# A change to a kernel

A Trainium2 kernel in raw Bass. Each change is traced through the code before it is run; then its result is given, and at the end why.

## The inputs

From the reference program:

~~~python
D_MODEL = 1024
BATCH = 1
SEQ = 1024
DEPTH = 2
N_MIXERS = 2
N_ATTN_LAYERS = (DEPTH + 1) // 2
N_MLSTM_LAYERS = DEPTH // 2
ATTN_HEADS = 16
ATTN_HEAD_DIM = D_MODEL // ATTN_HEADS
DILATION_PATTERNS = ((128, 1), (512, 4), (2048, 16))
N_GROUPS = len(DILATION_PATTERNS)
ATTN_GROUP_WIDTH = ATTN_HEADS * ATTN_HEAD_DIM
ATTN_IN_WIDTH = 3 * N_GROUPS * ATTN_GROUP_WIDTH
REL_BUCKETS = 32
REL_MAX_DISTANCE = 2048
MLSTM_HEADS = 4
MLSTM_V_DIM = D_MODEL // MLSTM_HEADS
MLSTM_QK_DIM = MLSTM_V_DIM // 2
MLSTM_CHUNK = 64
CONV_WIDTH = 4
MLSTM_QK_WIDTH = 2 * MLSTM_HEADS * MLSTM_QK_DIM
MLSTM_VW = MLSTM_HEADS * MLSTM_V_DIM
MLSTM_IN_WIDTH = MLSTM_QK_WIDTH + MLSTM_VW + D_MODEL + 2 * MLSTM_HEADS
D_FF = 4 * D_MODEL
EPS = 1e-6
kernel_name = "hybrid_dilated_attn_mlstm_trunk"
_drawn_inputs = setup_inputs
def setup_inputs(seed: int = 0) -> dict:
    key = jax.random.key(seed)
    ks = jax.random.split(key, 20)
    f32 = jnp.float32
    res_scale = (2.0 * DEPTH) ** -0.5
    nrm = lambda k, shape, sc: jax.random.normal(k, shape, f32) * sc
    f_bias = jnp.linspace(3.0, 6.0, MLSTM_HEADS, dtype=f32)
    gate_bias = jnp.concatenate([
        nrm(ks[9], (N_MLSTM_LAYERS, MLSTM_HEADS), 0.1),
        f_bias[None] + nrm(ks[10], (N_MLSTM_LAYERS, MLSTM_HEADS), 0.1)], axis=-1)
    return {
        "x": nrm(ks[0], (BATCH, SEQ, D_MODEL), 1.0),
        "mixer_norm": 1.0 + nrm(ks[1], (DEPTH, D_MODEL), 0.02),
        "mlp_norm": 1.0 + nrm(ks[2], (DEPTH, D_MODEL), 0.02),
        "rel_bias": nrm(ks[3], (REL_BUCKETS, N_GROUPS, ATTN_HEADS), 0.5),
        "attn_w_in": nrm(ks[4], (N_ATTN_LAYERS, D_MODEL, ATTN_IN_WIDTH), D_MODEL ** -0.5),
        "attn_q_gain": 1.0 + nrm(ks[5], (N_ATTN_LAYERS, N_GROUPS, ATTN_HEAD_DIM), 0.02),
        "attn_k_gain": 1.0 + nrm(ks[6], (N_ATTN_LAYERS, N_GROUPS, ATTN_HEAD_DIM), 0.02),
        "attn_w_out": nrm(ks[7], (N_ATTN_LAYERS, ATTN_GROUP_WIDTH, D_MODEL), ATTN_GROUP_WIDTH ** -0.5 * res_scale),
        "mlstm_w_in": nrm(ks[8], (N_MLSTM_LAYERS, D_MODEL, MLSTM_IN_WIDTH), D_MODEL ** -0.5),
        "mlstm_gate_bias": gate_bias,
        "mlstm_conv_w": nrm(ks[11], (N_MLSTM_LAYERS, CONV_WIDTH, MLSTM_QK_WIDTH), CONV_WIDTH ** -0.5),
        "mlstm_conv_b": nrm(ks[12], (N_MLSTM_LAYERS, MLSTM_QK_WIDTH), 0.02),
        "mlstm_out_gain": 1.0 + nrm(ks[13], (N_MLSTM_LAYERS, MLSTM_HEADS, MLSTM_V_DIM), 0.02),
        "mlstm_w_out": nrm(ks[14], (N_MLSTM_LAYERS, MLSTM_VW, D_MODEL), MLSTM_VW ** -0.5 * res_scale),
        "mlp_w_in": nrm(ks[15], (DEPTH, D_MODEL, D_FF), D_MODEL ** -0.5),
        "mlp_w_out": nrm(ks[16], (DEPTH, D_FF, D_MODEL), D_FF ** -0.5 * res_scale),
    }
def setup_inputs(seed=0):
    import zlib
    import numpy as np
    out = dict(_drawn_inputs(seed))
    spreads = {}
    factors = {'mixer_norm': 7.587,
     'mlp_norm': 3.364,
     'attn_q_gain': 8.0,
     'attn_k_gain': 8.0,
     'mlstm_conv_b': 200.0,
     'mlstm_out_gain': 186.36}
    for name, (base, spread) in spreads.items():
        noise = np.random.default_rng([zlib.crc32(name.encode()), seed]).standard_normal(out[name].shape)
        drawn = base * np.exp(spread * noise) if base else spread * noise
        out[name] = __import__('jax').numpy.asarray(drawn.astype(out[name].dtype))
    for name, factor in factors.items():
        out[name] = (out[name] * factor).astype(out[name].dtype)
    return out
~~~

## The kernel

This version passes the check below. Parts that the changes do not touch are left out, as marked.

~~~python
import math
from contextlib import ExitStack, contextmanager
import numpy as np
import concourse.bass as bass
from concourse import mybir
F32 = mybir.dt.float32
F32R = mybir.dt.float32r
ALU = mybir.AluOpType
ACT = mybir.ActivationFunctionType
AX = mybir.AxisListType
P = 128
DM = 1024
SEQ = 1024
KT = DM // P
TT = SEQ // P
HALF = 512
# ... lines 17 to 19 left out
HEADS = 16
HD = DM // HEADS
PAIRS = HEADS // 2
SECTIONS = PAIRS * NG
# ... lines 24 to 48 left out
def split_matmul(pe, out, a_hi, a_lo, b_hi, b_lo, first, last):
    pe.matmul(out, a_hi, b_hi, start=first, stop=False)
    pe.matmul(out, a_hi, b_lo, start=False, stop=False)
    return pe.matmul(out, a_lo, b_hi, start=False, stop=last)
# ... lines 53 to 87 left out
    for st in range(LAST_SUPER + 1):
        for j in range(TT):
            step(st, j)
class AttentionBuffers:
    def __init__(self, nc, ctx):
# ... lines 93 to 97 left out
        self.prob = sb("prob", [P, 2, 2, 2 * P])
        self.x_tiles = [b[:, i, :] for b in (self.v_raw, self.o_g0, self.w_bc) for i in range(2)]
        self.x_tiles += [self.o_g2[:, 0, :], self.prob[:].rearrange("p a h k -> p (a h k)")]
def attention_phase(nc, ones, ident, buffers, total, norm_gain, hT_hi, hT_lo, x_dram, rel_bias, onehot, wqkv, q_gain, k_gain,
                    bias_dram, yT_dram):
    with ExitStack() as ctx:
        sb = lambda n, s, d=F32: ctx.enter_context(nc.sbuf_tensor(n, s, d))
        ps = lambda n, s: ctx.enter_context(nc.psum_tensor(n, s, F32))
# ... lines 106 to 111 left out
        qk_hi = sb("qk_hi", [P, 2, 2, SEQ], F32R)
        qk_lo = sb("qk_lo", [P, 2, 2, SEQ], F32R)
# ... lines 114 to 133 left out
        neg_max = sb("neg_max", [P, 2, 2 * TT])
        stat_rows = sb("stat_rows", [4 * TT, P])
        w_bc, prob = buffers.w_bc, buffers.prob
        v_raw = buffers.v_raw[:].rearrange("p s (u c) -> p s u c", c=P)
        o_raw = [buffers.o_g0, total[:].rearrange("p (o t) -> p o t", o=1), buffers.o_g2]
        v_out = sb("v_out", [P, 2, P])
        x_tiles = buffers.x_tiles
        squares = [total[:]] + [shared[k % 2][:].rearrange("p g x -> p (g x)")[:, 0:SEQ] for k in range(1, KT)]
        compact = sb("compact", [64, NG, 2, 2, 16])
        top = sb("top", [64, 2, 16])
        diff = sb("diff", [64, NG, 2, 16])
        grown = sb("grown", [64, NG, 2, 16])
        part = sb("part", [64, NG, 2, 16])
        den = sb("den", [64, 2, 16])
        share = sb("share", [64, NG, 2, 16])
        ps_qk = [ps(f"ps_qk{i}", [P, HALF]) for i in range(2)]
        ps_t = ps("ps_t", [P, HALF])
        ps_s = [ps(f"ps_s{h}", [P, HALF]) for h in range(2)]
        ps_p = ps("ps_p", [P, HALF])
        ps_o = ps("ps_o", [P, HALF])
        ps_bias = [ps_p, ps_o, ps_s[0]]
        ps_mean = ps_s[1]
        stat_dram = nc.dram_tensor("stat_dram", [NG, 2, 2, SEQ], F32, kind="Internal").ap()
        v_dram = nc.dram_tensor("v_dram", [2, SEQ, P], F32, kind="Internal").ap()
        share_dram = nc.dram_tensor("share_dram", [NG, 2, SEQ], F32, kind="Internal").ap()
        raw_in = [sem(f"raw_in{i}") for i in range(4)]
        gains_in = sem("gains_in")
        bias_in = [sem(f"bias_in{g}") for g in range(NG)]
        w_hi_done, w_lo_done = sem("w_hi_done"), sem("w_lo_done")
        qk_mm, turned = sem("qk_mm"), sem("turned")
        scored, p_turned, pv_done = sem("scored"), sem("p_turned"), sem("pv_done")
        squared, reduced, rs_done, qkn_done = sem("squared"), sem("reduced"), sem("rs_done"), sem("qkn_done")
        var_done = sem("var_done")
        turn_hi, turn_lo = sem("turn_hi"), sem("turn_lo")
        v_kept, v_stored, v_in = sem("v_kept"), [sem(f"v_stored{i}") for i in range(2)], [sem(f"v_in{i}") for i in range(2)]
        v_hi_done, v_lo_done = sem("v_hi_done"), sem("v_lo_done")
        maxed, neg_done, exp_done = sem("maxed"), sem("neg_done"), sem("exp_done")
        p_hi_done, p_lo_done, o_done = sem("p_hi_done"), sem("p_lo_done"), sem("o_done")
        rows_done, rows_out = sem("rows_done"), sem("rows_out")
        compact_in = [sem(f"compact_in{g}") for g in range(2)]
        merge, diff_done, grown_done, share_done = sem("merge"), sem("diff_done"), sem("grown_done"), sem("share_done")
        share_out, wbc_in = sem("share_out"), [sem(f"wbc_in{i}") for i in range(2)]
        y_step, y_out = sem("y_step"), sem("y_out")
        set_done, half_set = sem("set_done"), sem("half_set")
        x_in, norm_in = [sem(f"x_in{k}") for k in range(KT)], sem("norm_in")
        h_hi_done, h_lo_done = sem("h_hi_done"), sem("h_lo_done")
        even_squared, odd_squared, summed = sem("even_squared"), sem("odd_squared"), sem("summed")
        mean_mm, mean_done, root_done = sem("mean_mm"), sem("mean_done"), sem("root_done")
        rel_in, hot_in, filled, zeroed, unit_set = sem("rel_in"), sem("hot_in"), sem("filled"), sem("zeroed"), sem("unit_set")
        bias_mm, bias_copied, bias_out = sem("bias_mm"), sem("bias_copied"), sem("bias_out")
        block = ctx.enter_context(nc.Block())
        def has_unit(st, j, back):
            return TT <= TT * st + j - back < TT * (SECTIONS + 1)
        def unit(st, j, back):
            sec, u = divmod(TT * (st - 1) + j - back, TT)
            return sec, u
        def v_loads(sec):
            return 64 * (sec // NG) + (16, 32, 64)[sec % NG]
        def unit_order(sec, half):
            rows = v_dram[sec % 2, half * HALF:(half + 1) * HALF]
            if sec % NG == 0:
                return [(v_raw[:, sec % 2, 4 * half:4 * half + 4, :], rows.rearrange("(u p) c -> p u c", p=P))]
            if sec % NG == 1:
                dest = v_raw[:, sec % 2].rearrange("p (r n) c -> p r n c", n=2)[:, :, half, :]
                return [(dest, rows.rearrange("(i r) c -> i r c", r=4))]
            src = rows.rearrange("(i u b) c -> b i u c", b=2, u=TT)
            return [(v_raw[64 * b + 32 * half:64 * b + 32 * half + 32, sec % 2], src[b]) for b in range(2)]
        def halves_needed(sec, u):
            if sec % NG == 0:
                return {0: [0], 4: [1]}.get(u, [])
            if sec % NG == 1:
                return {0: [0], 1: [1]}.get(u, [])
# ... lines 206 to 211 stand in the diff
            for n in range(TT):
                sp.dma_start(x_tiles[n], x_dram[n * P:(n + 1) * P, :]).then_inc(x_in[n], 16)
                if n >= 4:
                    sp.wait_ge(w_lo_done, n - 3)
                sp.dma_start(raw[:, n % 4], wqkv[n]).then_inc(raw_in[n % 4], 16)
            sp.dma_start(gains[0:HD, 0, :], q_gain).then_inc(gains_in, 16)
            sp.dma_start(gains[HD:P, 0, :], q_gain).then_inc(gains_in, 16)
            sp.dma_start(gains[0:HD, 1, :], k_gain).then_inc(gains_in, 16)
            sp.dma_start(gains[HD:P, 1, :], k_gain).then_inc(gains_in, 16)
            for n in range(TT, TT + 4):
                sp.wait_ge(w_lo_done, n - 3)
                sp.dma_start(raw[:, n % 4], wqkv[n]).then_inc(raw_in[n % 4], 16)
            sp.dma_start(rel[0:REL_BUCKETS, :], rel_bias.rearrange("b g h -> b (g h)")).then_inc(rel_in, 16)
            sp.wait_ge(summed, KT - 1)
            sp.dma_start(hot, onehot.rearrange("g b x -> b g x")).then_inc(hot_in, 16)
            def step(st, j):
                N = st
                T = TT * N + j
                if 1 <= T <= TT * SECTIONS:
                    sec, t = divmod(T - 1, TT)
                    if sec >= 2 and t == 0:
                        for half in range(2):
                            sp.wait_ge(v_in[half], v_loads(sec - 2))
                    sp.wait_ge(v_kept, T)
                    sp.dma_start(v_dram[sec % 2, t * P:(t + 1) * P, :], v_out[:, t % 2, :]).then_inc(v_stored[t % 2], 16)
                    if t % 4 == 3:
                        if sec == 0:
                            sp.wait_ge(h_lo_done, KT)
                            sp.wait_ge(summed, KT - 1)
                        if sec >= 2:
                            sp.wait_ge(v_lo_done, TT * (sec - 1))
                        for slot in range(2):
                            sp.wait_ge(v_stored[slot], 16 * (T // 2))
                        for dest, src in unit_order(sec, t // 4):
                            sp.dma_start(dest, src).then_inc(v_in[t // 4], 16)
                if TT * st + j + 12 < TT * SECTIONS:
                    sp.wait_ge(w_lo_done, T + 9)
                    sp.dma_start(raw[:, j % 4], wqkv[T + 12]).then_inc(raw_in[j % 4], 16)
                if st == 0 and j == 4:
                    sp.wait_ge(bias_copied, NG)
                    sp.dma_start(bias_dram.rearrange("g h x -> h g x"), vec).then_inc(bias_out, 16)
                if j == (2 if st else 6) and st < SECTIONS:
                    g, pair = st % NG, st // NG
                    if st == 0:
                        sp.wait_ge(bias_out, 16)
                    if st >= NG:
                        sp.wait_ge(neg_done, TT * N - 2 * TT)
                    base = (g * HEADS + 2 * pair) * BIAS_LEN
                    if g < 2:
                        sp.dma_start(bias[g][:], bass.AP(bias_dram.tensor, base, [[1, P], [BIAS_LEN, 2], [1, 2 * P]]))\
                            .then_inc(bias_in[g], 16)
                    else:
                        sp.dma_start(bias[g][0:64], bass.AP(bias_dram.tensor, base, [[1, 64], [BIAS_LEN, 2], [1, P]]))\
                            .then_inc(bias_in[g], 16)
                        sp.dma_start(bias[g][64:P, :, 0:64],
                                     bass.AP(bias_dram.tensor, base + 64, [[1, 64], [BIAS_LEN, 2], [1, 64]]))\
                            .then_inc(bias_in[g], 16)
                if j == 2 and 2 <= st <= SECTIONS + 1 and (st - 2) % NG < 2:
                    g, pair = (st - 2) % NG, (st - 2) // NG
                    rows = 2 * pair + g + 1
                    sp.wait_ge(rows_done, rows)
                    sp.dma_start(stat_dram[g].rearrange("s h (u q) -> (s h u) q", q=P), stat_rows[:]).then_inc(rows_out, 16)
                    sp.wait_ge(rows_out, 16 * rows)
                    for s in range(2):
                        for h in range(2):
                            src = stat_dram[g, s, h]
                            if g == 0:
                                sp.dma_start(compact[:, g, s, h, :], src.rearrange("(p c) -> p c", c=16))\
                                    .then_inc(compact_in[g], 16)
                            else:
                                sp.dma_start(compact[:, g, s, h, :].rearrange("p (r c) -> p r c", r=4),
                                             src.rearrange("(r p c) -> p r c", r=4, c=4)).then_inc(compact_in[g], 16)
# ... lines 284 to 305 left out
        @block.tensor
        def _(pe):
            def step(st, j):
                N = st
                T = TT * N + j
                U = T - TT
                par = st % 2
                def products(ks):
                    if st >= SECTIONS:
                        return
                    if T >= 2 and ks[0] == 0:
                        pe.wait_ge(qkn_done, T - 1)
                        pe.wait_ge(v_kept, T - 1)
                    for k in ks:
                        if T == 0:
                            pe.wait_ge(h_lo_done, k + 1)
                        if j == 0:
                            pe.wait_ge(w_hi_done, TT * N + k + 1)
                            pe.wait_ge(w_lo_done, TT * N + k + 1)
                        mm = split_matmul(pe, ps_qk[j % 2][:, 0:W3],
                                          hT_hi[:, k, j * P:(j + 1) * P], hT_lo[:, k, j * P:(j + 1) * P],
                                          w_hi[:, par, k, :], w_lo[:, par, k, :], k == 0, k == KT - 1)
                    if ks[-1] == KT - 1:
                        mm.then_inc(qk_mm, 1)
                def turn_tiles():
                    rows = j == 1 and 2 <= st <= SECTIONS and (st - 2) % NG < 2
                    tile = 1 <= T <= TT * SECTIONS
                    if not (rows or tile):
                        return
                    if T >= 2:
                        pe.wait_ge(turn_hi, T - 1)
                        pe.wait_ge(turn_lo, T - 1)
                    if tile:
                        if T == 1:
                            pe.wait_ge(unit_set, 2)
                        pe.wait_ge(qkn_done, T)
                        for a in range(2):
                            mm = pe.transpose(ps_t[:, a * P:(a + 1) * P], qkn[:, (j - 1) % 2, a * P:(a + 1) * P], ident[:])
                    if rows:
                        pe.wait_ge(exp_done, U - 1)
                        pe.wait_ge(neg_done, U - 1)
                        mm = pe.transpose(ps_t[0:4 * TT, 3 * P:4 * P], stat[:, (st - 2) % 2, :], ident[:])
                    mm.then_inc(turned, 1)
                def weigh_values():
                    if has_unit(st, j, 2):
                        sec, u = unit(st, j, 2)
                        g = sec % NG
                        whole = TT * sec + u
                        pe.wait_ge(p_hi_done, U - 1)
                        pe.wait_ge(p_lo_done, U - 1)
                        pe.wait_ge(v_hi_done, U - 1)
                        pe.wait_ge(v_lo_done, U - 1)
                        if has_unit(st, j, 3):
                            pe.wait_ge(o_done, U - 2)
                        first = 0 if has_prev(g, u) else 1
                        for b in range(first, 2):
                            slot = (whole - 1 + b) % 3
                            mm = split_matmul(pe, ps_o[:, 0:2 * P], v_hi[:, slot, :], v_lo[:, slot, :],
                                              pT_hi[:, b, :], pT_lo[:, b, :], b == first, b == 1)
                        mm.then_inc(pv_done, 1)
                def turn_probabilities():
                    if has_unit(st, j, 1):
                        sec, u = unit(st, j, 1)
                        g = sec % NG
                        pe.wait_ge(exp_done, U)
                        if has_unit(st, j, 2):
                            pe.wait_ge(p_hi_done, U - 1)
                            pe.wait_ge(p_lo_done, U - 1)
                        for h in range(2):
                            for b in range(0 if has_prev(g, u) else 1, 2):
                                c = (2 * b + h) * P
# ... lines 377 to 399 stand in the diff
                    products(range(KT // 2, KT))
                    turn_tiles()
                elif j == 0 and st >= 1:
                    products(range(KT // 2))
                    turn_tiles()
                    products(range(KT // 2, KT))
                else:
                    products(range(KT))
                    turn_tiles()
                if T == 2:
                    bias_rows()
                weigh_values()
                if j == 0:
                    turn_probabilities()
                    scores()
                else:
                    scores()
                    turn_probabilities()
            def means():
                pe.wait_ge(summed, KT - 1)
                pe.wait_ge(unit_set, 1)
                for t in range(TT):
                    mm = pe.matmul(ps_mean[:, t:t + 1], total[:, t * P:(t + 1) * P], ones[:, 0:1], start=True, stop=True)
                mm.then_inc(mean_mm, 1)
            def bias_rows():
                pe.wait_ge(rel_in, 16)
                pe.wait_ge(hot_in, 16)
                pe.wait_ge(filled, 1)
                for g in range(NG):
                    pe.matmul(ps_bias[g][0:HEADS, 0:BIAS_LEN], rel[:, g * HEADS:(g + 1) * HEADS], hot[:, g, :],
                              start=True, stop=True).then_inc(bias_mm, 1)
            run_supersteps(step)
        @block.scalar
        def _(act):
            def hi_part(n, slot, par, k):
                act.copy(w_hi[:, par, k, :], raw[:, slot, :]).then_inc(w_hi_done, 1)
            act.wait_ge(norm_in, 16)
            for k in range(KT):
                act.wait_ge(x_in[k], 16)
                act.activation(hT_hi[:, k, :], x_tiles[k], ACT.Copy, scale=norm_g[:, k:k + 1]).then_inc(h_hi_done, 1)
                act.wait_ge(raw_in[k % 4], 16 * (k // 4 + 1))
                hi_part(k, k % 4, 0, k)
                if k % 2 == 0:
                    if k >= 3:
                        act.wait_ge(summed, k - 2)
                    act.activation(squares[k], x_tiles[k], ACT.Square).then_inc(even_squared, 1)
            act.wait_ge(set_done, 2)
            def step(st, j):
                N = st
                T = TT * N + j
                U = T - TT
                par = st % 2
                def exponentials():
                    if has_unit(st, j, 1):
                        sec, u = unit(st, j, 1)
                        g, sp_ = sec % NG, sec % 2
                        act.wait_ge(neg_done, U)
                        if has_unit(st, j, 3):
# ... lines 458 to 464 stand in the diff
                def turned_tiles():
                    if 1 <= T <= TT * SECTIONS:
                        act.wait_ge(turned, T)
                        sec, t = divmod(T - 1, TT)
                        g = sec % NG
                        for a in range(2):
                            ins = act.activation(perm_dest(qk_hi[:, sec % 2, a, :], g, t * P, P),
                                                 perm_view(ps_t[:, a * P:(a + 1) * P], g, P), ACT.Copy,
                                                 scale=gains[:, a, g:g + 1])
                        ins.then_inc(turn_hi, 1)
                def outputs():
                    if has_unit(st, j, 2):
                        sec, u = unit(st, j, 2)
                        g = sec % NG
                        act.wait_ge(pv_done, U - 1)
                        if u == 0:
                            pair = sec // NG
                            if g == 0 and pair >= 2:
                                act.wait_ge(y_out, 16 * pair - 16)
                            if g >= 1 and pair >= 1:
                                act.wait_ge(y_step, 5 * pair - 5 + 2 * g)
                        ob = o_raw[g][:, (sec // NG) % 2 if g == 0 else 0, :]
                        act.copy(ob[0:HD, u * P:(u + 1) * P], ps_o[0:HD, 0:P])
                        act.copy(ob[HD:P, u * P:(u + 1) * P], ps_o[HD:P, P:2 * P]).then_inc(o_done, 1)
                def unit_values():
                    if has_unit(st, j, 1):
                        sec, u = unit(st, j, 1)
                        for half in halves_needed(sec, u):
                            act.wait_ge(v_in[half], v_loads(sec))
                        act.copy(v_hi[:, (U - 1) % 3, :], v_raw[:, sec % 2, u, :]).then_inc(v_hi_done, 1)
                def weights():
                    if st + 1 < SECTIONS:
                        if j == 0 and st >= 1:
                            act.wait_ge(qk_mm, TT * N)
                        act.wait_ge(raw_in[j % 4], 32 * N + 16 * (3 + j // 4))
                        hi_part(T, j % 4, (st + 1) % 2, j)
                def squares_and_values():
                    if st < SECTIONS:
                        act.wait_ge(qk_mm, T + 1)
                        if T >= 1:
                            act.wait_ge(reduced, T)
                        act.activation(sq[:], ps_qk[j % 2][:, 0:2 * P], ACT.Square).then_inc(squared, 1)
                        if T >= 2:
                            act.wait_ge(v_stored[j % 2], 16 * (T // 2))
                        if T == 0:
                            act.wait_ge(root_done, 1)
                        act.activation(v_out[:, j % 2, :], ps_qk[j % 2][:, 2 * P:W3], ACT.Copy, scale=r_col[:, j:j + 1])\
                            .then_inc(v_kept, 1)
                def turned_probabilities():
                    if has_unit(st, j, 1):
                        sec, u = unit(st, j, 1)
                        b0 = 0 if has_prev(sec % NG, u) else 1
                        act.wait_ge(p_turned, U)
                        act.copy(pT_hi[:, b0:2, :],
                                 ps_p[:].rearrange("p (b c) -> p b c", b=2)[:, b0:2, :]).then_inc(p_hi_done, 1)
                if st == 0:
                    weights()
                    squares_and_values()
                    turned_tiles()
                    return
                weights()
                exponentials()
                unit_values()
                if j == 3 and st >= 4 and (st - 4) % NG == 0:
                    act.wait_ge(diff_done, (st - 4) // NG + 1)
                    act.activation(grown[:], diff[:], ACT.Exp).then_inc(grown_done, 1)
                if j == 0:
                    turned_tiles()
                    squares_and_values()
                else:
                    squares_and_values()
                    turned_tiles()
                outputs()
                turned_probabilities()
            run_supersteps(step)
        @block.vector
        def _(dve):
            dve.memset(bias[2][64:P, :, 64:P], MASKED).then_inc(set_done, 1)
            dve.memset(rel[REL_BUCKETS:REL_BUCKETS + 1, :], MASKED).then_inc(filled, 1)
            def add_squares(k):
                if k % 2 == 0:
                    dve.wait_ge(even_squared, k // 2 + 1)
                else:
                    dve.wait_ge(odd_squared, k // 2 + 1)
                if k == 1:
                    dve.wait_ge(even_squared, 1)
                else:
                    dve.wait_ge(summed, k - 1)
                dve.tensor_tensor(total[:], total[:], squares[k], ALU.add).then_inc(summed, 1)
            dve.wait_ge(norm_in, 16)
            for k in range(KT):
                dve.wait_ge(h_hi_done, k + 1)
                dve.scalar_tensor_tensor(hT_lo[:, k, :], x_tiles[k], norm_g[:, k:k + 1], hT_hi[:, k, :].bitcast(F32),
                                         ALU.mult, ALU.subtract).then_inc(h_lo_done, 1)
                if k >= 2:
                    add_squares(k - 1)
            add_squares(KT - 1)
            dve.wait_ge(gains_in, 64)
            dve.tensor_scalar(gains[:, 0, :], gains[:, 0, :], HD ** -0.5, None, ALU.mult).then_inc(set_done, 1)
            def means():
                dve.wait_ge(mean_mm, 1)
                dve.tensor_scalar(mean[:], ps_mean[:, 0:TT], 1.0 / DM, EPS, ALU.mult, ALU.add).then_inc(mean_done, 1)
                dve.wait_ge(mean_done, 1)
                dve.tensor_scalar(eps_mean[:], mean[:], EPS, None, ALU.mult).then_inc(mean_done, 1)
                dve.wait_ge(mean_done, 2)
            def bias_rows():
                dve.wait_ge(bias_mm, NG)
                for g in range(NG):
                    dve.tensor_copy(vec[:, g, :], ps_bias[g][0:HEADS, 0:BIAS_LEN]).then_inc(bias_copied, 1)
            def step(st, j):
                N = st
                T = TT * N + j
                U = T - TT
                def maxima():
                    if has_unit(st, j, 1):
                        sec, u = unit(st, j, 1)
                        g, sp_ = sec % NG, sec % 2
                        n = 2 * P if has_prev(g, u) else P
                        if u == 0:
                            per = 16 if g < 2 else 32
                            dve.wait_ge(bias_in[g], per * (sec // NG) + per)
                        dve.wait_ge(scored, U)
                        dve.memset(held[:], 0.0)
# ... lines 588 to 594 stand in the diff
                        dve.tensor_scalar(neg_max[:, sp_, u:2 * TT:TT], stat[:, sp_, u:2 * TT:TT], -1.0, None,
                                          ALU.mult).then_inc(neg_done, 1)
                def turned_tiles():
                    if j == 1 and 2 <= st <= SECTIONS and (st - 2) % NG < 2:
                        if T <= TT * SECTIONS:
                            dve.wait_ge(turn_hi, T)
                        else:
                            dve.wait_ge(turned, T)
                        if st >= 3:
                            dve.wait_ge(rows_out, 16 * (2 * ((st - 2) // NG) + (st - 2) % NG))
                        dve.tensor_copy(stat_rows[:], ps_t[0:4 * TT, 3 * P:4 * P]).then_inc(rows_done, 1)
                    if 1 <= T <= TT * SECTIONS:
                        dve.wait_ge(turn_hi, T)
                        sec, t = divmod(T - 1, TT)
                        g = sec % NG
                        for a in range(2):
                            ins = dve.scalar_tensor_tensor(
                                perm_dest(qk_lo[:, sec % 2, a, :], g, t * P, P),
                                perm_view(ps_t[:, a * P:(a + 1) * P], g, P), gains[:, a, g:g + 1],
                                perm_dest(qk_hi[:, sec % 2, a, :].bitcast(F32), g, t * P, P), ALU.mult, ALU.subtract)
                        ins.then_inc(turn_lo, 1)
                def variances():
                    if st < SECTIONS:
                        dve.wait_ge(squared, T + 1)
                        if T >= 1:
                            dve.wait_ge(var_done, T)
                        dve.tensor_reduce(ss[:], sq[:].rearrange("p (h e) -> p h e", e=HD), AX.X, ALU.add)\
                            .then_inc(reduced, 1)
                        dve.wait_ge(reduced, T + 1)
                        if T >= 1:
                            dve.wait_ge(rs_done, T)
                        if T == 0:
                            means()
                        dve.scalar_tensor_tensor(var[:], ss[:], 1.0 / HD, eps_mean[:, j:j + 1].to_broadcast([P, 4]),
                                                 ALU.mult, ALU.add).then_inc(var_done, 1)
                def turned_probabilities():
                    if has_unit(st, j, 1):
                        sec, u = unit(st, j, 1)
                        b0 = 0 if has_prev(sec % NG, u) else 1
                        dve.wait_ge(p_hi_done, U)
                        dve.tensor_tensor(pT_lo[:, b0:2, :], ps_p[:].rearrange("p (b c) -> p b c", b=2)[:, b0:2, :],
                                          pT_hi[:, b0:2, :].bitcast(F32), ALU.subtract).then_inc(p_lo_done, 1)
                def normalise():
                    if st < SECTIONS:
                        dve.wait_ge(rs_done, T + 1)
                        dve.wait_ge(v_kept, T + 1)
                        if T >= 2:
                            dve.wait_ge(turned, T - 1)
                        dve.tensor_tensor(qkn[:, j % 2, :].rearrange("p (h e) -> p h e", e=HD),
                                          ps_qk[j % 2][:, 0:2 * P].rearrange("p (h e) -> p h e", e=HD),
                                          rs[:].rearrange("p (h o) -> p h o", o=1).to_broadcast([P, 4, HD]), ALU.mult)\
                            .then_inc(qkn_done, 1)
                if st == 0:
                    variances()
                    turned_tiles()
                    normalise()
                    if j == 3:
                        bias_rows()
                    return
                maxima()
                merge_step(st, j)
                if j == 0:
                    turned_tiles()
                    variances()
                else:
                    variances()
                    turned_tiles()
                normalise()
                turned_probabilities()
            def merge_step(st, j):
                if st >= 4 and (st - 4) % NG == 0:
                    pair = (st - 4) // NG
                    base = 10 * pair
                    if j == 1:
                        dve.wait_ge(exp_done, TT * st - TT)
# ... lines 670 to 726 left out
        def _(pool):
# ... lines 728 to 745 left out
            def step(st, j):
                N = st
                T = TT * N + j
                U = T - TT
# ... lines 750 to 752 left out
                if has_unit(st, j, 1):
                    sec, u = unit(st, j, 1)
                    slot = (U - 1) % 3
                    pool.wait_ge(v_hi_done, U)
# ... lines 757 to 767 left out
class WeightStream:
# ... lines 769 to 794 left out
    def block(self, n, k):
        cols = slice(k * P, (k + 1) * P)
        return self.hi[:, n % 2, cols], self.lo[:, n % 2, cols]
    def row(self, n, kk):
        cols = slice(kk * HALF, (kk + 1) * HALF)
        return self.hi[:, n % 2, cols], self.lo[:, n % 2, cols]
CONV = 4
# ... lines 802 to 808 left out
def half_cols(half):
    return slice(half * HALF, (half + 1) * HALF)
# ... lines 811 to 830 left out
def dense_block(nc, name, xT, total, rstd, ones, ident, hT_hi, hT_lo, hid, w_out, yT, yT_dram, y_gain, x_dram,
                w1, w2, mlp_gain, mixer_gain, vo_qk_pieces, make_mixer, out_dram):
    with ExitStack() as ctx:
# ... lines 834 to 892 left out
        ps = [ctx.enter_context(nc.psum_tensor(f"{name}_ps{i}", [P, HALF], F32)) for i in range(8)]
# ... lines 894 to 1032 left out
        def _(dve):
# ... lines 1034 to 1122 left out
            for n in range(QK_PIECES):
# ... lines 1124 to 1126 left out
                for half in range(2):
                    c0 = CONV - 1 + half * HALF
                    key = ("qk", n, half)
                    dve.wait_ge(product, produced(key))
                    dve.tensor_tensor(mix.padded[:, n % 2, c0:c0 + HALF], bank(key)[:], rstd[:, half_cols(half)], ALU.mult)\
# ... lines 1132 to 1160 left out
        def _(pe):
            def means(stage):
# ... lines 1163 to 1167 left out
                if stage == 1:
                    key = ("mean", 1, 2)
                    wait_bank(pe, key)
                    for t in range(TT):
                        mm = pe.matmul(bank(key)[:, t:t + 1], total[:, t * P:(t + 1) * P], ones[:, 0:1], start=True, stop=True)
                    mm.then_inc(product, 1)
            for n in range(KT):
                stream.ready(pe, n)
                for half in range(2):
                    key = ("out", n, half)
                    wait_bank(pe, key)
                    for k in range(KT):
# ... lines 1180 to 1182 left out
                        mm = split_matmul(pe, bank(key)[:], w_hi, w_lo, hid_hi[:, k, half_cols(half)], hid_lo[:, k, half_cols(half)],
                                          k == 0, k == KT - 1)
                    mm.then_inc(product, 1)
            for c in range(FCH):
                for q in range(2 * KT):
# ... lines 1188 to 1190 left out
                    for half in range(2):
                        key = ("mlp", c, q, half)
                        wait_bank(pe, key)
                        for k in range(KT):
# ... lines 1195 to 1199 left out
                            mm = split_matmul(pe, bank(key)[:], w_hi, w_lo, src_hi[:, k, half_cols(half)], src_lo[:, k, half_cols(half)],
                                              k == 0, k == KT - 1)
                        mm.then_inc(product, 1)
# ... lines 1203 to 1206 left out
            for n in range(QK_PIECES):
                stream.ready(pe, MIX0 + n)
                for half in range(2):
                    key = ("qk", n, half)
                    wait_bank(pe, key)
                    for k in range(KT):
# ... lines 1213 to 1215 left out
                        mm = split_matmul(pe, bank(key)[:], w_hi, w_lo, hT_hi[:, k, half_cols(half)], hT_lo[:, k, half_cols(half)],
                                          k == 0, k == KT - 1)
                    mm.then_inc(product, 1)
                if n == 0:
                    means(1)
                if n == 5:
                    pe.wait_ge(g_lo_done, 1)
                    for half in range(2):
                        key = ("gate", half)
                        wait_bank(pe, key)
                        for k in range(KT):
                            mm = split_matmul(pe, bank(key)[0:2 * MH, :], mix.g_hi[:, k, :], mix.g_lo[:, k, :],
                                              hT_hi[:, k, half_cols(half)], hT_lo[:, k, half_cols(half)], k == 0, k == KT - 1)
                        mm.then_inc(product, 1)
# ... lines 1230 to 1232 left out
            for t in range(TT):
                mm = pe.transpose(bank(turned)[:, t * 2 * MH:(t + 1) * 2 * MH], mix.gT[:, t * P:(t + 1) * P],
                                  ident[0:2 * MH, 0:2 * MH])
            mm.then_inc(product, 1)
            for n in range(VO_PIECES):
# ... lines 1238 to 1240 left out
                for kk in range(2):
                    k = 2 * (n % 4) + kk
                    w_hi, w_lo = stream.row(piece, kk)
                    for t in range(TT):
# ... lines 1245 to 1252 left out
                        cols = slice(t * P, (t + 1) * P)
                        mm = split_matmul(pe, ps[t][:], hT_hi[:, k, cols], hT_lo[:, k, cols], w_hi, w_lo, k == 0, k == KT - 1)
                        if k == KT - 1:
                            mm.then_inc(tile_mm, 1)
                if n % 4 != 3:
                    mm.then_inc(product, 1)
def mlstm_cell_phase(nc, ones, ident, gates, gate_bias, qk, v1, og_dram, yT):
    with ExitStack() as ctx:
        sb = lambda n, s, d=F32: ctx.enter_context(nc.sbuf_tensor(f"mc_{n}", s, d))
        psum = lambda n, s: ctx.enter_context(nc.psum_tensor(f"mc_{n}", s, F32))
# ... lines 1263 to 1286 left out
        W = sb("W", [P, MH, P])
# ... lines 1288 to 1299 left out
        ps_s = psum("ps_s", [P, HALF])
# ... lines 1301 to 1310 left out
        E_done, scored, k_turned, W_done, W_turned = sem("E_done"), sem("scored"), sem("k_turned"), sem("W_done"), sem("W_turned")
# ... lines 1312 to 1352 left out
        def _(act):
            act.wait_ge(prep, 2)
            act.activation(size[:], size[:], ACT.Exp, scale=-1.0).then_inc(lut, 1)
# ... lines 1356 to 1359 left out
            act.activation(inter[:], inter[:], ACT.Exp).then_inc(exps, 1)
            act.activation(floor[:], floor[:], ACT.Exp, scale=-1.0).then_inc(exps, 1)
            act.activation(decay[:], decay[:], ACT.Exp).then_inc(exps, 1)
            act.activation(key_w[:], key_w[:], ACT.Exp).then_inc(exps, 1)
            def key_weights(c):
# ... lines 1365 to 1368 left out
                for h in range(MH):
                    act.activation(E[:, c % 2, h, :], a_row[:, c, h, :], ACT.Exp, bias=neg_A[:, c, h:h + 1])\
# ... lines 1371 to 1409 left out
        def _(dve):
            def rows(c):
# ... lines 1412 to 1431 left out
            dve.tensor_copy(flat(b_sum), ps_s[:, 0:CH])
# ... lines 1433 to 1437 left out
            for c in range(CHUNKS):
                rows(c)
# ... lines 1440 to 1460 left out
            def weigh_scores(c):
                dve.wait_ge(scored, c + 1)
# ... lines 1463 to 1465 left out
                dve.tensor_tensor(W[:], ps_s[:].rearrange("p (h s) -> p h s", h=MH), E[:, c % 2], ALU.mult).then_inc(W_done, 1)
# ... lines 1467 to 1531 left out
        def _(pe):
            pe.wait_ge(prep, 4)
            pe.wait_ge(built, 7)
            pe.matmul(ps_s[:, 0:CH], upto[:], flat(log_f), start=True, stop=True).then_inc(cums, 1)
# ... lines 1536 to 1544 left out
            def scores(c):
                cols = slice(c * P, (c + 1) * P)
                if c >= 1:
                    pe.wait_ge(W_done, c)
                for h in range(MH):
                    mm = pe.matmul(ps_s[:, h * P:(h + 1) * P], qk[:, h, cols], qk[:, MH + h, cols], start=True, stop=True)
                mm.then_inc(scored, 1)
                if c >= 1:
                    pe.wait_ge(kw_done, c)
                for h in range(MH):
                    mm = pe.transpose(ps_k[:, h * P:(h + 1) * P], qk[:, MH + h, cols], ident[:])
                mm.then_inc(k_turned, 1)
            def turn_weights(c):
# ... lines 1558 to 1562 left out
                for h in range(MH):
                    mm = pe.transpose(ps_w[:, h * P:(h + 1) * P], W[:, h, :], ident[:])
                mm.then_inc(W_turned, 1)
# ... lines 1566 to 1581 left out
            def turn_y(c, part):
# ... lines 1583 to 1586 left out
                for j in range(4):
                    f = 4 * part + j
                    mm = pe.transpose(ps_w[:, j * P:(j + 1) * P], y[:, f * P:(f + 1) * P], ident[:])
                mm.then_inc(y_turned, 1)
# ... lines 1591 to 1607 left out
def trunk(nc, xT_in, mixer_gain, mlp_gain, rel_bias, onehot, wqkv, q_gain, k_gain, attn_wo, qk_pieces, vo_pieces,
# ... lines 1609 to 1612 left out
    with ExitStack() as ctx:
        ones = ctx.enter_context(nc.sbuf_tensor("ones", [P, P], F32))
        ident = ctx.enter_context(nc.sbuf_tensor("ident", [P, P], F32))
        ctx.enter_context(nc.sbuf_tensor("line_pad", [P, LINE_PAD], F32, side="right"))
        total = ctx.enter_context(nc.sbuf_tensor("total", [P, SEQ], F32, side="right"))
        with ExitStack() as first:
            buffers = AttentionBuffers(nc, first)
            hT_hi, hT_lo = first.enter_context(split_hidden(nc, "attn"))
# ... lines 1621 to 1623 left out
        with ExitStack() as cell:
            gates = cell.enter_context(nc.sbuf_tensor("mlstm_gates", [P, TT, 2 * MH], F32))
            with ExitStack() as dense:
                rstd = dense.enter_context(nc.sbuf_tensor("first_rstd", [P, SEQ], F32, side="right"))
                hT_lo = dense.enter_context(nc.sbuf_tensor("first_hT_lo", [P, KT, SEQ], F32R, side="right"))
                hT_hi = dense.enter_context(nc.sbuf_tensor("first_hT_hi", [P, KT, SEQ], F32R, side="right"))
                with ExitStack() as early:
                    hid = hidden_buffers(nc, early, "first")
                qk = cell.enter_context(nc.sbuf_tensor("mlstm_qk", [P, QK_PIECES, SEQ], F32))
                v1 = cell.enter_context(nc.sbuf_tensor("mlstm_v1", [P, TT, MH, VW], F32))
                make_mixer = lambda inner: Mixer(nc, inner, qk, v1, gates, og_dram, gate_w, conv_w, conv_b)
                dense_block(nc, "first", xT, total, rstd, ones, ident, hT_hi, hT_lo, hid, attn_wo, None, yT_dram, None, xT_in,
# ... lines 1636 to 1641 left out
        hT_lo = ctx.enter_context(nc.sbuf_tensor("second_hT_lo", [P, KT, SEQ], F32R, side="right"))
        hT_hi = ctx.enter_context(nc.sbuf_tensor("second_hT_hi", [P, KT, SEQ], F32R, side="right"))
# ... lines 1644 to 1686 left out
~~~

## The check

Each version is built for the chip and then run in the instruction-level simulator with its race detector on. The run must end, and the outputs must be finite and agree with the reference within bounds. A version can fail by a data race, a semaphore race, a deadlock, NaN or inf, wrong values, a read of memory that it has not written, or a refusal by the build. The simulator fills memory that was never written with NaN and refuses most reads of bytes that still belong to an earlier tile.

## Change 1, to the kernel above

~~~diff
--- before.py
+++ after.py
@@ -206,6 +206,9 @@
             return [0, 1] if u == 0 else []
         def has_prev(g, u):
             return u > 0 if g == 0 else (u % 2 == 1 if g == 1 else False)
+        def unit_scores(h, g, u):
+            c0 = 2 * P * (u % 2)
+            return ps_s[h][:, c0 + (0 if has_prev(g, u) else P):c0 + 2 * P]
         @block.sync
         def _(sp):
             sp.dma_start(norm_g[:], norm_gain).then_inc(norm_in, 16)
@@ -377,23 +380,23 @@
                                 mm = pe.transpose(ps_p[:, c:c + P], prob[:, u % 2, h, b * P:(b + 1) * P], ident[:])
                         mm.then_inc(p_turned, 1)
                 def scores():
-                    if has_unit(st, j, 0):
-                        sec, u = unit(st, j, 0)
+                    if j % 2 == 0 and has_unit(st, j, 0):
+                        sec, first = unit(st, j, 0)
                         g, sp_ = sec % NG, sec % 2
                         if j == 0:
                             pe.wait_ge(turn_hi, T)
                             pe.wait_ge(turn_lo, T)
                         if has_unit(st, j, 1):
                             pe.wait_ge(exp_done, U)
-                        k0 = (u - 1) * P if has_prev(g, u) else u * P
-                        c0 = 0 if has_prev(g, u) else P
-                        for h in range(2):
-                            rows = slice(HD * h, HD * h + HD)
-                            mm = split_matmul(pe, ps_s[h][:, c0:2 * P],
-                                              qk_hi[rows, sp_, 0, u * P:(u + 1) * P], qk_lo[rows, sp_, 0, u * P:(u + 1) * P],
-                                              qk_hi[rows, sp_, 1, k0:(u + 1) * P], qk_lo[rows, sp_, 1, k0:(u + 1) * P],
-                                              True, True)
-                        mm.then_inc(scored, 1)
+                        for u in (first, first + 1):
+                            k0 = (u - 1) * P if has_prev(g, u) else u * P
+                            for h in range(2):
+                                rows = slice(HD * h, HD * h + HD)
+                                mm = split_matmul(pe, unit_scores(h, g, u),
+                                                  qk_hi[rows, sp_, 0, u * P:(u + 1) * P], qk_lo[rows, sp_, 0, u * P:(u + 1) * P],
+                                                  qk_hi[rows, sp_, 1, k0:(u + 1) * P], qk_lo[rows, sp_, 1, k0:(u + 1) * P],
+                                                  True, True)
+                            mm.then_inc(scored, 1)
                 if T == 1:
                     products(range(KT // 2))
                     means()
@@ -458,7 +461,7 @@
                             act.wait_ge(p_turned, U - 2)
                         c0 = 0 if has_prev(g, u) else P
                         for h in range(2):
-                            a = act.activation(prob[:, u % 2, h, c0:2 * P], ps_s[h][:, c0:2 * P], ACT.Exp,
+                            a = act.activation(prob[:, u % 2, h, c0:2 * P], unit_scores(h, g, u), ACT.Exp,
                                                bias=neg_max[:, sp_, h * TT + u:h * TT + u + 1],
                                                accum_out=stat[:, sp_, (2 + h) * TT + u:(2 + h) * TT + u + 1])
                         a.then_inc(exp_done, 1)
@@ -588,7 +591,7 @@
                         for h in range(2):
                             width = 2 * P if g < 2 else P
                             rev = bass.AP(bias[g][:].tensor, h * width + n - 1, [[2 * width, P], [-1, n]])
-                            s = ps_s[h][:, 2 * P - n:2 * P]
+                            s = unit_scores(h, g, u)
                             dve.tensor_tensor_reduce(s, s, rev, 1.0, -3.0e38, ALU.add, ALU.max,
                                                      stat[:, sp_, h * TT + u:h * TT + u + 1]).then_inc(maxed, 1)
                         dve.wait_ge(maxed, 2 * U)
~~~

### Trace

1. The hunks, in order.
 - Hunk 1 adds `unit_scores(h, g, u)`: columns of `ps_s[h]` starting at `2 * P * (u % 2)`, either 256 wide or the last 128 of that half.
 - Hunk 2 makes TensorE's `scores()` run only for even `j`. It issues units `first` and `first + 1` with one wait on `exp_done`, and increments `scored` once per unit.
 - Hunk 3 moves the Exp source to `unit_scores`.
 - Hunk 4 moves the VectorE in-place add/max `s` to `unit_scores`.
 - No semaphore, tensor or wait is added. The odd-step wait on `exp_done` disappears.

2. Shapes and bounds. `ps_s[h]` is `[P, HALF]`, 512 fp32, one 2 KiB bank.
 - Even u without prev gives 128:256, and with prev 0:256. Odd u with prev gives 256:512, and without prev 384:512.
 - The right-hand side `k0:(u + 1) * P` has width 256 with prev and 128 without, matching each output.
 - The Exp destination `prob[..., c0:2 * P]` has the same width as its source.
 - In the maxima, `n` is 256 or 128 by the same `has_prev`, so `s` and `rev` agree.
 - Each output stays inside one bank. Operand kinds are unchanged, with one PSUM tensor input to the VectorE instruction and fp32 writes. Nothing here is illegal.

3. Who writes what is read? Unit 0 of group 0 uses 128:256 and unit 1 uses 256:512. Each half is written by its own three-matmul group with start True on the first. The start clears written bits over the whole bank, but unit 0's group is already finished in TensorE's program order, and matmuls complete in order. A cleared bit does not change data. So no partial sum is lost, and no read meets an unwritten column.

4. Are the operands of the second unit ready?
 - At st = 1, j = 0, T = 8: `pe.wait_ge(turn_hi, T)` and `turn_lo` reach 8, so all eight tiles of section 0 are in `qk_hi`/`qk_lo`. Unit 1 reads only section 0, and so does the pair (6, 7) at j = 6.
 - For overwriting, `turned_tiles` at st = 1, j = 1 writes section 1, the other parity. Section 2 reuses parity 0 from st = 2, j = 1, after section 0's last pair was issued even earlier than before. Its transposes also come later on TensorE, and `turned` covers the earlier matmuls. This closes.

5. Counts of `scored`.
 - At st = 1, j = 0 it goes to 1 and then 2. At j = 2 it reaches 3, 4, and at j = 6 it reaches 7, 8.
 - A middle trip: st = 2, j = 4, U = 12 gives 13, 14.
 - Last: st = SECTIONS, j = 6 gives TT*SECTIONS. At st = SECTIONS + 1, j = 0 `has_unit(st, j, 0)` is false, and the maxima there wait for `scored >= U = TT*SECTIONS`, which is met.
 - Only TensorE increments, so the threshold has one meaning.

6. Is there a cycle of waits? At j = 2, U = 2, TensorE waits `exp_done >= 2`.
 - That needs Exp of unit 1, which needs `neg_done >= 2`. That in turn needs the maxima of unit 1 with `scored >= 2`, already given at j = 0.
 - Exp at U = 2 has no `has_unit(st, j, 3)` wait; at U = 3 it waits `p_turned` 1, given at j = 1.
 - At j = 1, `turn_probabilities` waits `exp_done >= 1`, which depends on `scored` 1.
 - At j = 0 of later supersteps, `turn_probabilities` precedes `scores`, as ordered in `step`.
 - The steps feeding the maxima, `turned_probabilities` on both engines, wait for transposes already earlier in TensorE's order. No cycle appears.

7. Overwrite by a later pair: at j = 2, units 2 and 3 overwrite both halves. `pe.wait_ge(exp_done, U)` with U = 2 covers Exp of units 0 and 1, which follow the maxima through `neg_done`. So the one wait covers both halves.

8. With two units in a bank, can the maxima of unit 1 on VectorE meet Exp of unit 0 on ScalarE? Before, `scored` for unit 1 implied `exp_done` of unit 0. Now `scored` is already 2.
 - VectorE's step j = 1 ends in `turned_probabilities`, which does `dve.wait_ge(p_hi_done, U)` with U = 1.
 - `p_hi_done` 1 follows `p_turned` 1, which follows `pe.wait_ge(exp_done, U)` with U = 1.
 - The maxima of unit 1 come in step j = 2, after that wait. The waited-on chain therefore orders them behind Exp of unit 0, and this suspicion is closed by the `p_hi_done` wait.

9. Can the maxima of unit 0 meet TensorE's writes of unit 1? At st = 1, j = 0 TensorE issues:
 - unit 0 into `ps_s[0]` columns 128:256
 - unit 0 into `ps_s[1]` columns 128:256, with `scored` becoming 1
 - unit 1 into `ps_s[0]` columns 256:512, three matmuls, with no wait in front
 - unit 1 into `ps_s[1]`, with `scored` becoming 2

 VectorE at st = 1, j = 1 has U = 1 and runs `dve.wait_ge(scored, U)`, which passes at 1. After `dve.memset(held[:], 0.0)` comes `tensor_tensor_reduce` on `unit_scores(0, 0, 0)`: a read and a write of `ps_s[0]`, all 128 partitions. Nothing orders it against the three matmuls of unit 1 into the same bank. The waits printed before it in VectorE's stream, such as `qkn_done`'s predecessors and `bias_in`, say nothing about `scored` 2.

10. Do disjoint columns rescue it? The Trainium skill's PSUM page says that a TensorE write and a VectorE access to one bank and quadrant at once raise `PSUM_COLLISION`, even at different columns, and that guarding must go by bank and quadrant. Both accesses cover all four quadrants. In the earlier code `scored` came after the last write to either bank until `exp_done` released them, so the bank had one owner. Now the first of the two increments hands the bank over while TensorE still writes it.

11. The pattern repeats at every even `first`. At U = 12, `scored` 13 releases the maxima of unit 12 while unit 13 is being written. ScalarE's Exp of unit `first` rests on `neg_done`, descended from the same early `scored`, so it is likewise unordered against the pair's second writes. The left-out maxima lines show in part only; between the `scored` wait and the reduce nothing printed waits on TensorE again.

12. Remaining places. `ps_bias` and `ps_mean` share these banks only at st = 0. `bias_rows` and `means` on VectorE precede the wait chain to `turn_lo` 8, so they are finished before the first scores. `prob[:, u % 2]` reuse is still guarded by `p_turned` U − 2. `stat` and `neg_max` indexing is unchanged.

13. Weighing. Values, counts, bounds and liveness hold. The one fault is the unordered use of `ps_s[h]` by TensorE (second unit) and VectorE (first unit), first at st = 1 between steps 0 and 1. No wait closes it, so the forecast is a PSUM bank conflict reported by the race detector. The remaining doubt is whether the detector judges by bank or only by bytes.

Verdict before the run: it fails with a data race (chance of passing: 13 in 100).

### Result

The version failed with a data race.

~~~text
PsumBankConflict: PSUM bank conflict (core 0): DVE READ(ps_s0) and the earlier PE WRITE(ps_s0) both use PSUM bank 3, partitions 0-31, and nothing orders them: the earlier instruction is PE instruction #252 and engine DVE is only synchronized with PE instructions through #249.
Prior Instruction I-1686 :  PE Matmult out=[dt.float32@ps_s0_set+256:[[512, 128], [1, 256]]] in=[dt.float32r@qk_hi_set+1024:[[4096, 64], [1, 256]], dt.float32r@qk_lo_set+128:[[4096, 64], [1, 128]]] start_tensor_calc=False stop_tensor_calc=True tile_size=(64, 128) tile_position=(0, 0) 
Current Instruction I-16119 : DVE TENSOR_TENSOR_REDUCE_ADD_MAX out=[dt.float32@ps_s0_set+128:[[512, 128], [1, 128]], dt.float32@stat_set:[[64, 128], [1, 1]]] in=[dt.float32@ps_s0_set+128:[[512, 128], [1, 128]], dt.float32@bias0_set+127:[[512, 128], [-1, 128]], -300000000000000000000000000000000000000, 1] isa_opcode=174 verify=True op_name=TENSOR_TENSOR_REDUCE_ADD_MAX rd1_en=True subdim=0 shape=CustomDveShape.TTSS imm2=0.0 row=1 perf_max=0 stateful=False 
~~~

## Trying a fix

Step 9 found it. The message's PE WRITE(ps_s0) at column 256 is unit 1's matmul, #252; the DVE READ(ps_s0) at column 128 is unit 0's reduce, synchronized only through #249. `scored` must be raised after both units, with the VectorE threshold counted in pairs.

~~~diff
--- before.py
+++ after.py
@@ -397,5 +397,5 @@
                                                   qk_hi[rows, sp_, 1, k0:(u + 1) * P], qk_lo[rows, sp_, 1, k0:(u + 1) * P],
                                                   True, True)
-                            mm.then_inc(scored, 1)
+                        mm.then_inc(scored, 1)
                 if T == 1:
                     products(range(KT // 2))
@@ -587,5 +587,5 @@
                             per = 16 if g < 2 else 32
                             dve.wait_ge(bias_in[g], per * (sec // NG) + per)
-                        dve.wait_ge(scored, U)
+                        dve.wait_ge(scored, (U + 1) // 2)
                         dve.memset(held[:], 0.0)
                         for h in range(2):
~~~

One increment now follows all twelve or fewer matmuls of a pair, and U = 1, 2 wait for 1, U = 3, 4 for 2. The next pair still waits for `exp_done` of both units, so banks change owner whole. The old per-unit `scored` also implied TensorE progress; for `v_hi` slots the earlier `pv_done` wait in `outputs` replaces it. A left-out wait on `scored` is the main risk, likely absent. Chance of passing: 88 in 100.

The patched version passed the check.

The pass confirms that the race is gone and no left-out wait on `scored` misfired, which the forecast had guessed ("likely absent"); the patched version was not run on a chip. The patch cures the fault and keeps the paired issue. The try's "twelve or fewer" is loose: a pair always has twelve matmuls, two units by two heads by three. The patch gives up only the overlap at j = 0 of the first unit's maxima, and of its Exp, with the second unit's writes. The printed lines show no other place to mend.

## Why change 1 failed

The rule that decides the case stands in the message and on the Trainium skill's PSUM page: engines must be kept apart by bank and quadrant, not by address. In the kernel before the change, one `scored` followed each unit's last write, and the next unit's writes waited on `exp_done`. By the skill page a chip would be harmed whenever the accesses overlap: `PSUM_COLLISION`, wrong reads and mostly dropped writes. Chip: not run.

The trace in hindsight. The forecast was right, and steps 9 and 10 decided it. Step 11 is false in "The left-out maxima lines show in part only": no maxima line is left out of the printed kernel, and lines 588 to 594 stand in the fourth hunk of change 1 too.

Step 11 is also false in "The pattern repeats at every even `first`" and in its example at U = 12. For j = 2, 4 and 6, `step` on TensorE runs `scores()` before `turn_probabilities()`, so `p_turned` U follows the writes of both units. The `p_hi_done` wait that ends the same VectorE step orders them before the next maxima. Only at j = 0, where `turn_probabilities()` comes first or has no unit, are the second unit's writes left unordered, so the fault recurs once per section.

The Exp overlap in step 11 is likewise real by the code only for the first unit of a section, since for j = 2, 4 and 6 ScalarE's own `p_turned` wait orders it. It was not reported, and it is gone in the patched version, because `neg_done` there follows the writes of both units.

The result settles step 13's doubt: the detector judges by bank. Step 8's closure holds: the patched version adds no wait between the Exp of one unit and the maxima of the next, and it passed.

To carry over. When a change lets two work units share a PSUM bank and quadrant but still signals after each one, check that the first signal does not release a read or a write by another engine while the second unit is being written, even into disjoint columns.
